# Hybrid retention and gated convolution block with RMS normalisation and output projection

A Trainium2 kernel in Tile, and a series of changes to it. Each change is traced through the code, then its result is given.

The kernel transposes 512 tokens of width 2048 into channel-major tiles, splits fp32 values into high and low float32r parts, and multiplies the parts, leaving out low times low, on the tensor engine into PSUM. `pieces` is a list of weight slices; `run` loads them on the sync queue, splits them on the scalar and vector engines, and calls each piece's `use`, then takes one entry of `background`. The K and first V projections use plain accumulation, the 40 `group_s` projections use a seven-product block scheme whose products are evacuated into the single tile `ev` and recombined by `combine`, and results go to DRAM tiles such as `gate_d`, `v_d` and `ret_d`. Retention runs as background steps between the convolution up-projection pieces, after which the branches are merged and projected out. Tile derives the waits from tile accesses in program order, and pools are opened and closed by phase so that their bytes can be reused.

## The inputs

The reference program's inputs, by name, type and shape:

~~~text
x: float32 [1, 512, 2048]
norm_gain: float32 [1, 2048]
w_in: float32 [1, 2048, 12288]
decay_logit_fwd: float32 [1, 8]
decay_logit_bwd: float32 [1, 8]
ret_gn_gain: float32 [1, 1024]
conv_w: float32 [1, 3, 1024]
w_branch: float32 [1, 2, 1024, 2048]
w_out: float32 [1, 2048, 2048]
final_gain: float32 [2048]
~~~

## The kernel

This version passes the check below.

~~~python
from contextlib import ExitStack
import numpy as np
import concourse.bass as bass
import concourse.tile as tile
from concourse import mybir
from concourse.masks import make_identity
from concourse._compat import with_exitstack
F32 = mybir.dt.float32
F32R = mybir.dt.float32r
I32 = mybir.dt.int32
AF = mybir.ActivationFunctionType
ALU = mybir.AluOpType
PSUM = bass.MemoryType.PSUM
P = 128
S = 512
D = 2048
H = 8
KT = D // P
NT = S // P
BW = 1024
EPS = 1e-6
TW = S + (NT - 1) * P
OFF = (NT - 1) * P
@with_exitstack
def hybrid_block_kernel(
    ctx: ExitStack,
    tc: tile.TileContext,
    x: bass.AP,
    norm_gain: bass.AP,
    w_in: bass.AP,
    logit_f: bass.AP,
    logit_b: bass.AP,
    gn_gain: bass.AP,
    conv_w: bass.AP,
    w_branch: bass.AP,
    w_out: bass.AP,
    final_gain: bass.AP,
    rope: bass.AP,
    out: bass.AP,
):
    nc = tc.nc
    xs = x[0].rearrange("(t p) d -> t p d", p=P)
    outs = out[0].rearrange("(t p) d -> t p d", p=P)
    const = ctx.enter_context(tc.tile_pool(name="const", bufs=1))
    big = ctx.enter_context(tc.tile_pool(name="big", bufs=1))
    tpp = ctx.enter_context(tc.tile_pool(name="tp", bufs=3, reuse_waits="tile"))
    WF = 7 * 256
    dr = ctx.enter_context(tc.tile_pool(name="dr", bufs=1, space=bass.MemoryType.DRAM))
    psx = ExitStack()
    pools = {"ps": psx.enter_context(tc.tile_pool(name="psA", bufs=2, space=PSUM))}
    def acc_tile():
        return pools["ps"].tile([P, 2, S], F32, name="acc", tag="acc")
    def T():
        return tpp.tile([P, 2, S], F32, name="T", tag="T")
    warm = const.tile([P, 1], F32, name="warm")
    nc.gpsimd.memset(warm, 0.0)
    nc.scalar.activation(warm, warm, AF.Copy)
    ident = const.tile([P, P], F32, name="ident")
    make_identity(nc, ident)
    NG, GG, CW = KT, BW // P, 3 * BW // P
    NROW = GG + CW
    colp = const.tile([P, NG + NROW], F32, name="colp")
    lg = const.tile([P, 2, H], F32, name="lg")
    XC = D // S
    ssx = const.tile([P, NT, XC], F32, name="ssx")
    gate_d = dr.tile([2, KT, P, S], F32, name="gate_d")
    ret_d = dr.tile([GG, P, S], F32, name="ret_d")
    conv_d = dr.tile([GG, P, S], F32, name="conv_d")
    m1_d = dr.tile([KT, P, S], F32, name="m1_d")
    k_d = dr.tile([H, P, S], F32, name="k_d")
    q_d = dr.tile([H, P, S], F32, name="q_d")
    g_d = dr.tile([H, P, S], F32, name="g_d")
    v_d = dr.tile([H // 2, P, NT * 2 * P], F32, name="v_d")
    a21_d = dr.tile([2, KT // 2, P, 256], F32R, name="a21_d")
    hx = ExitStack()
    rsx = ExitStack()
    rsp = rsx.enter_context(tc.tile_pool(name="rsp", bufs=1, side="right", reuse_waits="tile"))
    rsrow = rsp.tile([P, S], F32, name="rsrow")
    rs2row = rsp.tile([P, S], F32, name="rs2row")
    rot = rsp.tile([P, 2, S], F32, name="rot")
    pools["wp"] = hx.enter_context(tc.tile_pool(name="wp", bufs=3, side="right", reuse_waits="tile"))
    RS = -8192.0
    def rsqrt_col(pool, a, y, t):
        nc.vector.tensor_scalar(
            y.bitcast(I32), a.bitcast(I32), -0.5, float(0x5F3759DF), op0=ALU.mult, op1=ALU.add
        )
        s = 1.0
        for _ in range(3):
            nc.vector.scalar_tensor_tensor(t, y, a, y, op0=ALU.mult, op1=ALU.mult)
            nc.vector.scalar_tensor_tensor(y, t, -3.0 * s * s, y, op0=ALU.add, op1=ALU.mult)
            s *= -2.0 * s * s
        assert s == RS
    pieces = []
    fin = {}
    state = {"loaded": 0, "split": 0, "used": 0, "full": False, "banks": 0, "limit": 0}
    def pin(ins):
        if not state["full"]:
            tc.keep_in_program_order(ins)
    def load(pc, lo=0, hi=None):
        a, b = pc["dims"]
        if lo == 0:
            pc["F"] = pools["wp"].tile([P, pools.get("WF", WF)], F32, name="raw", tag="raw", bufs=3)
            pc["raw"] = pc["F"][:, : a * b].rearrange("p (a b) -> p a b", a=a)
        pin(nc.sync.dma_start(out=pc["raw"][:, lo:hi], in_=pc["src"][:, lo:hi]))
    def split(pc, lo=0, hi=None):
        a, b = pc["dims"]
        if lo == 0:
            fl = []
            for n, k in (("whi", 3), ("wlo", 2)):
                if pc.get("last", 8) < 8 - k:
                    fl.append(fin[n][pc["last"]])
                else:
                    fl.append(pools["wp"].tile([P, pools.get("WF", WF)], F32R, name=n, tag=n, bufs=k))
            if pc.get("forms"):
                sums(pc)
                pc["w"] = fl
                split_to(fl[0], fl[1], pc["F"])
                return
            pc["w"] = [f[:, : a * b].rearrange("p (a b) -> p a b", a=a) for f in fl]
        split_to(pc["w"][0][:, lo:hi], pc["w"][1][:, lo:hi], pc["raw"][:, lo:hi])
    def sums(pc):
        f = pc["F"]
        low = f[:, 0:512].rearrange("p (r c x) -> p r c x", r=2, c=2)
        b12 = f[:, 512:1024].rearrange("p (r c x) -> p r c x", r=2, c=2)[:, :, 1, :]
        s = f[:, 1024:].rearrange("p (f r x) -> p f r x", f=3, r=2)
        b21, b22 = low[:, :, 0, :], low[:, :, 1, :]
        diag = bass.AP(b22.tensor, b22.offset, [b22.ap[0], [256, 2], [384, 2], [1, P]])
        both21 = b21.unsqueeze(2).broadcast_to([P, 2, 2, P])
        nc.vector.tensor_tensor(s[:, 0:2].rearrange("p f r x -> p r f x"), diag, both21, op=ALU.add)
        nc.vector.tensor_tensor(b21, s[:, 1], b22, op=ALU.add)
        nc.vector.tensor_tensor(s[:, 2], b21, b12, op=ALU.add)
    def split_to(hi, lo, src):
        pin(nc.scalar.activation(hi, src, AF.Copy))
        pin(nc.vector.tensor_tensor(lo, src, hi.bitcast(F32), op=ALU.subtract))
    def mm3(acc, l, r, start, stop, **kw):
        (lh, ll), (rh, rl) = l, r
        pin(nc.tensor.matmul(acc, lh, rh, start=start, stop=False, **kw))
        pin(nc.tensor.matmul(acc, lh, rl, start=False, stop=False, **kw))
        pin(nc.tensor.matmul(acc, ll, rh, start=False, stop=stop, **kw))
    background = []
    def split_upto(n):
        while state["split"] < min(n, state["limit"]):
            split(pieces[state["split"]])
            state["split"] += 1
    def run(upto):
        while state["used"] < upto:
            i = state["used"]
            while state["loaded"] < min(i + 4, state["limit"]):
                load(pieces[state["loaded"]])
                state["loaded"] += 1
            split_upto(i + (3 if i >= XC - 1 else 1))
            pieces[i]["use"](pieces[i])
            state["used"] += 1
            if background:
                for f in background.pop(0):
                    f()
    win = w_in[0].rearrange("(k p) c -> p k c", p=P)
    def group(src, nk, rhs, post, mid=None, ahead=None):
        st = {}
        for q in range(nk // 4):
            def use(pc, q=q):
                if q == 0:
                    st["acc"] = acc_tile()
                    if ahead:
                        ahead()
                wh, wl = pc["w"]
                first = bool(mid) and q == 0
                for n in range(8):
                        j, k = (n % 2, n // 2) if first else (n // 4, n % 4)
                        kt = 4 * q + k
                        c = slice(j * P, (j + 1) * P)
                        for t, r in rhs(kt):
                            mm3(
                                st["acc"][:, j, t : t + r.shape[2]],
                                (wh[:, k, c], wl[:, k, c]),
                                (r[:, 0], r[:, 1]),
                                kt == 0,
                                kt == nk - 1,
                                skip_group_check=True,
                            )
                        if n == 1 and mid:
                            mid(q)
                if q == nk // 4 - 1:
                    post(st["acc"])
            pieces.append({"dims": (4, 256), "src": src[:, 4 * q : 4 * q + 4, :], "use": use})
    def group_s(src, post):
        st = {}
        order = [
            ("b11", "d4", 0), ("b12", "a11", 1), ("u", "a22", 2), ("b22", "a12", 3),
            ("z", "a7", 4), ("w", "d6", 5), ("v", "a1", 6),
        ]
        for q in range(KT // 4):
            def use(pc, q=q):
                if q == 0:
                    tiles = [fin["p7"].tile([P, 2, 256], F32, name="acc", tag="acc") for _ in order]
                    st["acc"] = tiles if state["banks"] else [tiles[i] for i in (4, 5, 6, 2, 3, 0, 1)]
                    state["banks"] += 1
                for n, (b, a, place) in enumerate(order):
                    acc = st["acc"][n]
                    for r in range(2):
                        wh, wl = [weight_form(w, b, r) for w in pc["w"]]
                        x = token_form(a, q + 4 * r)
                        first, last = q == 0 and r == 0, q == KT // 4 - 1 and r == 1
                        nc.tensor.matmul(acc, wh, x, start=first, stop=False, skip_group_check=True)
                        nc.tensor.matmul(acc[:, 1, :], wl, x[:, 0], start=False, stop=last, skip_group_check=True)
                    if q == KT // 4 - 1:
                        nc.scalar.activation(EV()[:, :, place, :], acc, AF.Copy)
                if q == KT // 4 - 1:
                    sum_parts()
                    if pc.get("defer"):
                        state["defer"] = lambda: post(combine())
                    else:
                        post(combine())
            rows = src.rearrange("p (i q) c -> p i q c", q=4)[:, :, q, :]
            pieces.append({"dims": (4, 256), "src": rows, "use": use, "forms": True})
    def EV():
        return fin["ev"]
    def sum_parts():
        e = EV()
        nc.gpsimd.dma_start(out=e[:, 0, 0:7, :], in_=e[:, 1, 0:7, :], accum_op=ALU.add)
    def weight_form(w, name, r):
        at = {"v": 0, "b22": 128, "b11": 512, "b12": 640}
        if name in at:
            o = 256 * r + at[name]
        else:
            o = 1024 + 256 * "zuw".index(name) + 128 * r
        return w[:, o : o + 128]
    def token_form(name, j):
        if name in ("a11", "a12", "a22"):
            return h_part(j + 8 * (name[2] == "1"), 256 * (name[1] == "2"))
        i = ("d6", "d4", "a1", "a7").index(name)
        return part["forms"][j % 4][:, :, j // 4, i, :]
    def combine():
        e = EV()[:, 0]
        t = T()
        flat = t.rearrange("p j (i s) -> p (j i) s", i=2)
        s, back = e[:, 0:2, :], e[:, 3, :]
        back = bass.AP(back.tensor, back.offset, [back.ap[0], [-256, 2], [1, 256]])
        nc.vector.tensor_tensor(flat[:, 1:3, :], s, e[:, 2:4, :], op=ALU.add)
        nc.vector.tensor_tensor(s, s, back, op=ALU.subtract)
        m1 = e[:, 6:7, :].broadcast_to([P, 2, 256])
        nc.vector.tensor_tensor(s, s, m1, op=ALU.add)
        nc.vector.tensor_tensor(flat[:, 0:4:3, :], s, e[:, 4:6, :], op=ALU.add)
        return t
    def token_forms(j):
        f4 = T().rearrange("p k (i s) -> p (k i) s", i=2)
        add = lambda o, x: nc.vector.tensor_tensor(o, x[:, 0].bitcast(F32), x[:, 1].bitcast(F32), op=ALU.add)
        for n, (kt, t) in enumerate(((8 + j, 0), (8 + j, 256))):
            add(f4[:, n], h_part(kt, t))
        add(f4[:, 2:4].rearrange("p i s -> p (i s)"), h1[:, :, j, :])
        g = T().rearrange("p k (i s) -> p (k i) s", i=2)
        a21 = f4[:, 1:2, :].broadcast_to([P, 2, 256])
        nc.vector.tensor_tensor(g[:, 0:2, :], a21, f4[:, 0:4:3, :], op=ALU.subtract)
        nc.vector.tensor_tensor(g[:, 2, :], f4[:, 0, :], g[:, 1, :], op=ALU.subtract)
        nc.vector.tensor_tensor(g[:, 3, :], f4[:, 2, :], g[:, 2, :], op=ALU.subtract)
        fm = part["forms"][j % 4]
        split_to(fm[:, 0, j // 4], fm[:, 1, j // 4], g)
    def group_tok(src, post):
        st = {}
        for q in range(KT // 4):
            def use(pc, q=q):
                if q == 0:
                    st["acc"] = acc_tile()
                wh, wl = pc["w"]
                av = st["acc"].rearrange("p b (u c) -> p (b u) c", u=2)
                for t in range(NT):
                    for k in range(4):
                        kt = 4 * q + k
                        c = slice(t % 2 * P, (t % 2 + 1) * P)
                        x = h_part(kt, t // 2 * 256)
                        mm3(
                            av[:, t, :],
                            (x[:, 0, c], x[:, 1, c]),
                            (wh[:, k, :], wl[:, k, :]),
                            kt == 0 and t % 2 == 0,
                            kt == KT - 1,
                            skip_group_check=True,
                        )
                if q == KT // 4 - 1:
                    post(st["acc"])
            pieces.append({"dims": (4, 256), "src": src[:, 4 * q : 4 * q + 4, :], "use": use})
    h1 = big.tile([P, 2, KT // 2, S], F32R, name="h1", tag="h1")
    h00 = big.tile([P, 2, KT // 2, 256], F32R, name="h00", tag="h00")
    hold = {}
    def h_part(kt, t):
        j = kt % 8
        if kt < 8:
            return h1[:, :, j, t : t + 256]
        return (hold["h10"] if t else h00)[:, :, j, :]
    def h_rows(kt):
        if kt < 8:
            return [(0, h1[:, :, kt, :])]
        return [(0, h_part(kt, 0)), (256, h_part(kt, 256))]
    part = {}
    rps = {}
    def tmp(n="tmp"):
        return rps["sb"].tile([P, S], F32, name=n, tag="tmp", bufs=5)
    xst = ExitStack()
    xp = xst.enter_context(tc.tile_pool(name="xp", bufs=2, side="right", reuse_waits="tile"))
    rows = xp.tile([NROW, P], F32, name="rows", bufs=1)
    grow = xp.tile([NG, P], F32, name="grow", bufs=1)
    nc.scalar.dma_start(out=grow, in_=norm_gain[0].rearrange("(a p) -> a p", p=P))
    lraw = xp.tile([P, 2, H], F32, name="lraw", bufs=1)
    onesf = const.tile([P, P], F32, name="onesf")
    nc.gpsimd.memset(onesf, 1.0 / P)
    xb = [xp.tile([P, 2, NT, S], F32, name=f"xb{i}", tag="xb") for i in range(2)]
    xc = [xb[c // 2][:, c % 2] for c in range(XC)]
    def load_x(c, lo=0, hi=S):
        for t in range(NT):
            pin(nc.sync.dma_start(out=xc[c][:, t, lo:hi], in_=xs[t][:, c * S + lo : c * S + hi]))
    def split_k(k):
        if k % 2:
            split(pieces[0], k - 1, k + 1)
    def transpose_x(c, then=None):
        for k in range(NT):
            kt = c * NT + k
            pt = xps.tile([P, S], F32, name="xtp")
            for t in range(NT):
                pin(nc.tensor.transpose(pt[:, t * P : (t + 1) * P], xc[c][:, t, k * P : (k + 1) * P], ident))
            g = colp[:, kt : kt + 1]
            for t, o in h_rows(kt):
                pin(nc.scalar.activation(o[:, 0], pt[:, t : t + o.shape[2]], AF.Copy, scale=g))
            for t, o in h_rows(kt):
                pin(
                    nc.vector.scalar_tensor_tensor(
                        o[:, 1], pt[:, t : t + o.shape[2]], g, o[:, 0].bitcast(F32), op0=ALU.mult, op1=ALU.subtract
                    )
                )
            if then:
                then(k)
    def square_x(c):
        for t in range(NT):
            junk = xp.tile([P, S], F32, name="junk", tag="junk")
            pin(nc.scalar.activation(junk, xc[c][:, t, :], AF.Square, accum_out=ssx[:, t, c : c + 1]))
    def mid_x(q):
        if q < XC - 1:
            transpose_x(q + 1)
            split_upto(q + 2)
            square_x(q)
    def rms_x():
        a = const.tile([P, NT], F32, name="msx")
        nc.vector.tensor_reduce(a, ssx, axis=mybir.AxisListType.X, op=ALU.add)
        nc.vector.tensor_scalar(a, a, 1.0 / D, EPS, op0=ALU.mult, op1=ALU.add)
        rs = const.tile([P, NT], F32, name="rsx")
        for t in range(NT):
            c = slice(t, t + 1)
            rsqrt_col(const, a[:, c], rs[:, c], ssx[:, t, 0:1])
        nc.vector.tensor_scalar(rs, rs, 1.0 / RS, None, op0=ALU.mult)
        sp = xps.tile([P, S], F32, name="xtp")
        tt = T()
        for t in range(NT):
            b = tt[:, 0, t * P : t * P + P]
            nc.vector.tensor_scalar(b[:, :P], onesf, rs[:, t : t + 1], None, op0=ALU.mult)
            nc.tensor.transpose(sp[:, t * P : (t + 1) * P], b[:, :P], ident)
        nc.vector.tensor_scalar(rsrow, sp, float(P), None, op0=ALU.mult)
        nc.vector.tensor_tensor(rs2row, rsrow, rsrow, op=ALU.mult)
        for i in range(2):
            nc.vector.tensor_tensor(rot[:, i, :], rot[:, i, :], rsrow, op=ALU.mult)
        return rs
    def log_decays():
        l16 = lraw.rearrange("p a h -> p (a h)")
        t = T()[:, 0, :]
        u, z, z2, pz, w = [t[:, 16 * i : 16 * i + 16] for i in range(5)]
        nc.vector.tensor_scalar(u, l16, -1.0, None, op0=ALU.mult)
        nc.vector.tensor_tensor(u, u, l16, op=ALU.min)
        nc.scalar.activation(u, u, AF.Exp)
        nc.vector.tensor_scalar(w, u, 2.0, None, op0=ALU.add)
        nc.vector.reciprocal(w, w)
        nc.vector.tensor_tensor(z, u, w, op=ALU.mult)
        nc.vector.tensor_tensor(z2, z, z, op=ALU.mult)
        nc.vector.tensor_scalar(pz, z2, 1.0 / 19, None, op0=ALU.mult)
        for k in range(8, 0, -1):
            nc.vector.scalar_tensor_tensor(pz, pz, 1.0 / (2 * k + 1), z2, op0=ALU.add, op1=ALU.mult)
        nc.vector.scalar_tensor_tensor(pz, pz, 1.0, z, op0=ALU.add, op1=ALU.mult)
        nc.vector.tensor_scalar(w, l16, 0.0, None, op0=ALU.min)
        nc.vector.scalar_tensor_tensor(
            lg.rearrange("p a h -> p (a h)"), pz, -2.0, w, op0=ALU.mult, op1=ALU.add
        )
        nc.vector.tensor_scalar(lg[:, 1, :], lg[:, 1, :], -1.0, None, op0=ALU.mult)
    brs = {}
    heads = {}
    def both(row):
        return row.unsqueeze(1).broadcast_to([P, 2, S])
    def pair(d, i):
        return d[2 * i : 2 * i + 2].rearrange("d p s -> p d s")
    def rotary_post(d, i):
        def post(acc):
            if "rs" not in rps:
                rps["rs"] = rms_x()
            sw = T()
            r = T() if acc.tensor.name.startswith("acc") else acc
            nc.scalar.activation(sw[0:64], acc[64:128], AF.Copy)
            nc.scalar.activation(sw[64:128], acc[0:64], AF.Copy)
            nc.vector.tensor_tensor(r, acc, both(rot[:, 0, :]), op=ALU.mult)
            nc.vector.tensor_tensor(sw, sw, both(rot[:, 1, :]), op=ALU.mult)
            nc.vector.tensor_tensor(r, r, sw, op=ALU.add)
            nc.gpsimd.dma_start(out=pair(d, i), in_=r)
        return post
    def v_post(i):
        def post(acc):
            v = T().rearrange("p a b -> p (a b)")
            av = acc.rearrange("p b (u c) -> p (b u) c", u=2)
            for t in range(NT):
                nc.scalar.activation(v[:, t * 256 : t * 256 + 256], av[:, t, :], AF.Copy, scale=rps["rs"][:, t : t + 1])
            nc.gpsimd.dma_start(out=v_d[i], in_=v)
        return post
    def g_post(i):
        def post(t):
            nc.vector.tensor_tensor(t, t, both(rsrow), op=ALU.mult)
            sg = T()
            nc.scalar.activation(sg, t, AF.Sigmoid)
            for j in range(2):
                c = colp[:, NG + 2 * i + j : NG + 2 * i + j + 1]
                nc.vector.scalar_tensor_tensor(sg[:, j], t[:, j], c, sg[:, j], op0=ALU.mult, op1=ALU.mult)
            nc.gpsimd.dma_start(out=pair(g_d, i), in_=sg)
        return post
    SCALE = float(np.float32(P) ** np.float32(-0.5))
    def decay_table(h):
        tb = rps["sb"].tile([P, TW], F32, name="tb", bufs=1)
        dist = rps["dist"]
        nc.vector.tensor_scalar(tb, dist, lg[:, 1, h : h + 1], None, op0=ALU.mult)
        nc.vector.scalar_tensor_tensor(tb, dist, lg[:, 0, h : h + 1], tb, op0=ALU.mult, op1=ALU.min)
        nc.scalar.activation(tb, tb, AF.Exp)
        heads[h]["tb"] = tb
    def score(h, m):
        hd = heads[h]
        (qh, ql), (kh, kl) = hd["q"], hd["k"]
        sp = rps["p"].tile([P, S], F32, name="sp", tag="sp")
        c = slice(m * P, (m + 1) * P)
        mm3(sp, (kh[:, c], kl[:, c]), (qh, ql), True, True)
        s = tmp()
        o0 = OFF - m * P
        nc.vector.scalar_tensor_tensor(s, sp, SCALE, hd["tb"][:, o0 : o0 + S], op0=ALU.mult, op1=ALU.mult)
        sh = rps["sb"].tile([P, S], F32R, name="sh", bufs=3)
        sl = rps["sb"].tile([P, S], F32R, name="sl", bufs=3)
        split_to(sh, sl, s)
        hd["s", m] = (sh, sl)
    def outp(h, m):
        hd = heads[h]
        if m == 0:
            hd["o"] = rps["p"].tile([P, S], F32, name="op", tag="op")
        vh, vl = hd["v"]
        mm3(hd["o"], (vh[:, m, h % 2, :], vl[:, m, h % 2, :]), hd["s", m], m == 0, m == NT - 1)
    def square(h):
        hd = heads[h]
        sq = tmp()
        nc.scalar.activation(sq, hd["o"], AF.Square)
        sh = rps["sb"].tile([P, S], F32R, name="sh", bufs=3)
        sl = rps["sb"].tile([P, S], F32R, name="sl", bufs=3)
        nc.vector.tensor_copy(sh, sq)
        nc.vector.tensor_tensor(sl, sq, sh.bitcast(F32), op=ALU.subtract)
        hd["sq"] = (sh, sl)
    def rms_o(h):
        hd = heads[h]
        sh, sl = hd["sq"]
        mp = rps["p"].tile([P, S], F32, name="sp", tag="sp")
        ones = rps["ones"]
        nc.tensor.matmul(mp, ones, sh, start=True, stop=False)
        nc.tensor.matmul(mp, ones, sl, start=False, stop=True)
        a = tmp()
        nc.vector.tensor_scalar(a, mp, EPS, None, op0=ALU.add)
        y = tmp()
        nc.scalar.activation(y, a, AF.Ln)
        nc.scalar.activation(y, y, AF.Exp, scale=-0.5)
        hd["a"], hd["y"] = a, y
    def finish(h):
        hd = heads[h]
        a, y = hd["a"], hd["y"]
        t = tmp()
        nc.vector.scalar_tensor_tensor(t, y, -0.5, y, op0=ALU.mult, op1=ALU.mult)
        nc.vector.tensor_tensor(t, t, a, op=ALU.mult)
        nc.vector.scalar_tensor_tensor(y, t, 1.5, y, op0=ALU.add, op1=ALU.mult)
        nc.vector.tensor_tensor(y, hd["o"], y, op=ALU.mult)
        nc.vector.tensor_tensor(y, y, hd["g"], op=ALU.mult)
        nc.gpsimd.dma_start(out=ret_d[h], in_=y)
    def fetch(i):
        v = T()
        nc.gpsimd.dma_start(out=v.rearrange("p a b -> p (a b)"), in_=v_d[i])
        heads[2 * i, "v"] = v
    def split_v(i):
        sb = rps["sb"]
        v = heads[2 * i, "v"].rearrange("p a (t e) -> p (a t) e", t=4)
        hi = sb.tile([P, NT, 2, P], F32R, name="vh", bufs=1)
        lo = sb.tile([P, NT, 2, P], F32R, name="vl", bufs=1)
        split_to(hi.rearrange("p t j e -> p (t j) e"), lo.rearrange("p t j e -> p (t j) e"), v)
        for h in (2 * i, 2 * i + 1):
            heads.setdefault(h, {})["v"] = (hi, lo)
    def fetch_head(h):
        hd = heads.setdefault(h, {})
        for n, d in (("k", k_d), ("q", q_d)):
            hd[n + "f"] = rps["sb"].tile([P, S], F32, name="st", tag="st", bufs=3)
            nc.gpsimd.dma_start(out=hd[n + "f"], in_=d[h])
    def split_head(h):
        hd = heads[h]
        for n in ("k", "q"):
            hi = rps["sb"].tile([P, S], F32R, name=n + "h")
            lo = rps["sb"].tile([P, S], F32R, name=n + "l")
            split_to(hi, lo, hd[n + "f"])
            hd[n] = (hi, lo)
    def fetch_g(h):
        heads[h]["g"] = rps["sb"].tile([P, S], F32, name="g", tag="g", bufs=1)
        nc.gpsimd.dma_start(out=heads[h]["g"], in_=g_d[h])
    def retention_program():
        L = lambda f, *v: (lambda: f(*v))
        steps = [[] for _ in range(6 * (H // 2) + 3)]
        for i in range(H // 2):
            a, b = 2 * i, 2 * i + 1
            own = [
                [L(split_v, i), L(split_head, a), L(decay_table, a), L(fetch_head, b)],
                [L(score, a, 0), L(score, a, 1)],
                [L(outp, a, 0), L(outp, a, 1), L(score, a, 2), L(score, a, 3), L(fetch_g, a)],
                [L(outp, a, 2), L(outp, a, 3), L(square, a), L(split_head, b), L(decay_table, b)],
                [L(score, b, 0), L(score, b, 1), L(rms_o, a)] + ([L(fetch, i + 1), L(fetch_head, a + 2)] if b + 1 < H else []),
                [L(outp, b, 0), L(outp, b, 1), L(score, b, 2), L(score, b, 3), L(finish, a), L(fetch_g, b)],
                [L(outp, b, 2), L(outp, b, 3), L(square, b)],
                [L(rms_o, b)],
                [L(finish, b)],
            ]
            for k, s in enumerate(own):
                steps[6 * i + k] += s
        n = 22
        return [sum(steps[k * len(steps) // n : (k + 1) * len(steps) // n], []) for k in range(n)]
    hTf = h_rows
    def cols(base, i):
        return win[:, :, base + 256 * i : base + 256 * i + 256]
    for i in range(4):
        kp = rotary_post(k_d, i)
        if i == 0:
            kl = lambda acc, kp=kp: background.extend([[], [lambda: kp(acc)]])
            group(cols(BW, i), KT, hTf, kl, mid_x)
        else:
            group(cols(BW, i), KT, hTf, kp)
    for i in range(2):
        group_tok(cols(2 * BW, i), v_post(i))
    n_a = len(pieces)
    wb = [w_branch[0, n].rearrange("(k p) c -> p k c", p=P) for n in range(2)]
    def gate_post(i):
        n, d = i // 8, i % 8
        def post(t):
            nc.vector.tensor_tensor(t, t, both(rsrow), op=ALU.mult)
            nc.scalar.activation(t, t, AF.Sigmoid)
            nc.gpsimd.dma_start(out=pair(gate_d[n], d), in_=t)
        return post
    cs = {}
    def conv_posts(i):
        def cc_post(t):
            cs["u"] = t
        def cx_post(t):
            u = cs["u"]
            nc.vector.tensor_tensor(u, u, t, op=ALU.mult)
            nc.vector.tensor_tensor(u, u, both(rs2row), op=ALU.mult)
            y = cs["y"] = t
            for j in range(2):
                col = [colp[:, NG + GG + k * GG + 2 * i + j : NG + GG + k * GG + 2 * i + j + 1] for k in range(3)]
                nc.scalar.activation(y[:, j, :], u[:, j, :], AF.Copy, scale=col[1])
                nc.vector.scalar_tensor_tensor(
                    y[:, j, 1:S], u[:, j, 0 : S - 1], col[0], y[:, j, 1:S], op0=ALU.mult, op1=ALU.add
                )
                nc.vector.scalar_tensor_tensor(
                    y[:, j, 0 : S - 1], u[:, j, 1:S], col[2], y[:, j, 0 : S - 1], op0=ALU.mult, op1=ALU.add
                )
        def cb_post(t):
            y = cs["y"]
            nc.vector.tensor_tensor(t, t, y, op=ALU.mult)
            nc.vector.tensor_tensor(t, t, both(rsrow), op=ALU.mult)
            cs["y"] = t
        def cg_post(t):
            nc.vector.tensor_tensor(t, t, both(rsrow), op=ALU.mult)
            y = cs["y"]
            nc.vector.tensor_tensor(y, t, y, op=ALU.mult)
            nc.scalar.activation(t, t, AF.Sigmoid)
            nc.vector.tensor_tensor(t, t, y, op=ALU.mult)
            nc.gpsimd.dma_start(out=conv_d[2 * i : 2 * i + 2].rearrange("d p s -> p d s"), in_=t)
        return ((1, cc_post), (2, cx_post), (0, cb_post), (3, cg_post))
    others = [(cols(0, i), rotary_post(q_d, i)) for i in range(4)] + [(cols(3 * BW, i), g_post(i)) for i in range(4)]
    others += [(cols(8 * BW, i), gate_post(i)) for i in list(range(8, 16)) + list(range(8))]
    for i in range(BW // 256):
        for n, (off, post) in enumerate(conv_posts(i)):
            group_s(cols((4 + off) * BW, i), post)
            for _ in range((1, 2, 1, 2)[n]):
                group_s(*others.pop(0))
    assert not others
    pieces[-1]["defer"] = True
    n_s = len(pieces)
    mT = []
    ms = {}
    def load_gate(i):
        g = T()
        nc.gpsimd.dma_start(out=g, in_=pair(gate_d[1], i))
        ms["g", i] = g
    def conv_up_post(i):
        def post(acc):
            t = ms["g", i]
            nc.vector.tensor_tensor(t, acc, t, op=ALU.mult)
            nc.gpsimd.dma_start(out=pair(m1_d, i), in_=t)
        return post
    def slot(n, i):
        return rps["stg"][:, n, i % 2]
    def load_merge(i):
        nc.gpsimd.dma_start(out=slot(0, i), in_=pair(gate_d[0], i))
        nc.gpsimd.dma_start(out=slot(1, i), in_=pair(m1_d, i))
    def ret_up_post(i):
        def post(acc):
            t = slot(0, i)
            nc.vector.tensor_tensor(t, acc, t, op=ALU.mult)
            nc.vector.tensor_tensor(t, t, slot(1, i), op=ALU.add)
            k = slice(2 * i, 2 * i + 2)
            split_to(mT[0][:, k, :], mT[1][:, k, :], t)
            if i + 2 < D // 256:
                load_merge(i + 2)
        return post
    def up_group(n, i, post):
        c = slice(i * 256, (i + 1) * 256)
        if n == 1:
            ahead = lambda: load_gate(i)
            group(wb[n][:, :, c], BW // P, lambda kt: brs[n](kt), post, ahead=ahead)
        else:
            group(wb[n][:, :, c], BW // P, lambda kt: brs[n](kt), post)
    for n in range(2):
        up_group(1, n, conv_up_post(n))
    for i in range(2, 4):
        group_tok(cols(2 * BW, i), v_post(i))
        up_group(1, i, conv_up_post(i))
    for i in range(4, 8):
        up_group(1, i, conv_up_post(i))
    n_r = len(pieces)
    for i in range(D // 256):
        up_group(0, i, ret_up_post(i))
    n_up = len(pieces)
    def load_branch(n, i):
        d = (ret_d, conv_d)[n]
        t = T()
        nc.gpsimd.dma_start(out=t, in_=pair(d, i))
        k = slice(2 * i, 2 * i + 2)
        hi, lo = (bt[i][:, 0], bt[i][:, 1]) if n else (rps["br0"][:, 0, k, :], rps["br0"][:, 1, k, :])
        split_to(hi, lo, t)
    wo = w_out[0].rearrange("(k p) c -> p k c", p=P)
    NE = D // S
    def out_tile(e, t, acc, c0=0, w=S):
        c = slice(e * S + c0, e * S + c0 + w)
        y = fin["y"][t]
        nc.vector.tensor_tensor(y[:, c], acc, y[:, c], op=ALU.add)
        i = e + (c0 > 0)
        junk = fin["pool"].tile([P, S], F32, name="junk", tag="junk", bufs=1)
        nc.scalar.activation(junk[:, :w], y[:, c], AF.Square, accum_out=fin["ss"][:, t, i : i + 1])
        a = fin["a"][:, t : t + 1]
        if c.stop < D:
            nc.vector.tensor_scalar(a, fin["ss"][:, t, i : i + 1], 1.0 / D, EPS if i == 0 else a, op0=ALU.mult, op1=ALU.add)
            nc.gpsimd.tensor_tensor(y[:, c], y[:, c], fin["g"][:, c], op=ALU.mult)
            return
        nc.vector.tensor_scalar(a, fin["ss"][:, t, i : i + 1], 1.0 / D, a, op0=ALU.mult, op1=ALU.add)
        rs = fin["rs"][:, t : t + 1]
        rsqrt_col(fin["pool"], a, rs, fin["t"][:, t : t + 1])
        def put(lo, hi):
            nc.sync.dma_start(out=outs[t][:, lo:hi], in_=y[:, lo:hi])
        k = [0, 384, 768, 1280, D]
        nc.scalar.activation(y[:, k[0] : k[1]], y[:, k[0] : k[1]], AF.Copy, scale=rs)
        put(k[0], k[1])
        nc.vector.tensor_scalar(y[:, k[2] : k[3]], y[:, k[2] : k[3]], rs, None, op0=ALU.mult)
        put(k[2], k[3])
        nc.scalar.activation(y[:, k[1] : k[2]], y[:, k[1] : k[2]], AF.Copy, scale=rs)
        put(k[1], k[2])
        nc.vector.scalar_tensor_tensor(y[:, c], y[:, c], rs, fin["g"][:, c], op0=ALU.mult, op1=ALU.mult)
        nc.vector.tensor_scalar(y[:, k[3] : c.start], y[:, k[3] : c.start], rs, None, op0=ALU.mult)
        put(k[3], k[4])
    def out_group(e):
        st, cut = {}, []
        last = e == NE - 1
        for q in range(KT // 2):
            def use(pc, q=q):
                if q == 0 and not last:
                    pool = fin["ps2"] if e % 2 == 0 else pools["ps"]
                    st["acc"] = [pool.tile([P, 2, S], F32, name="acc", tag="acc") for _ in range(2)]
                st[q] = pc["w"]
                if not last:
                    for t in range(NT):
                        for k in range(2):
                            kt = 2 * q + k
                            c = slice(t * P, (t + 1) * P)
                            mm3(
                                st["acc"][t // 2][:, t % 2, :],
                                (mT[0][:, kt, c], mT[1][:, kt, c]),
                                (pc["w"][0][:, k, :], pc["w"][1][:, k, :]),
                                kt == 0,
                                kt == KT - 1,
                            )
                    if q == KT // 2 - 1:
                        for t in range(NT):
                            out_tile(e, t, st["acc"][t // 2][:, t % 2, :])
                elif q == KT // 2 - 1:
                    for t in range(NT):
                        c = slice(t * P, (t + 1) * P)
                        w = S if t < NT - 1 else S // 2
                        for b in range(S // w):
                            acc = acc_tile()
                            f = slice(b * w, (b + 1) * w)
                            for kt in range(KT):
                                wh, wl = st[kt // 2]
                                mm3(
                                    acc[:, 0, :w],
                                    (mT[0][:, kt, c], mT[1][:, kt, c]),
                                    (wh[:, kt % 2, f], wl[:, kt % 2, f]),
                                    kt == 0,
                                    kt == KT - 1,
                                )
                            out_tile(e, t, acc[:, 0, :w], b * w, w)
            pc = {"dims": (2, S), "src": wo[:, 2 * q : 2 * q + 2, e * S : (e + 1) * S], "use": use}
            if last:
                pc["last"] = q
            cut.append(pc)
        return cut
    NX = 5
    cuts = [out_group(e) for e in range(NE)]
    for e in range(NE - 1):
        for q, pc in enumerate(cuts[e]):
            pieces.append(pc)
            if e == NE - 2 and 1 <= q <= NX:
                pieces.append(cuts[-1][q - 1])
    pieces.extend(cuts[-1][NX:])
    state["limit"] = n_s
    h10x = ExitStack()
    h10p = h10x.enter_context(tc.tile_pool(name="h10", bufs=1, reuse_waits="tile"))
    hold["h10"] = h10p.tile([P, 2, KT // 2, 256], F32R, name="h10")
    load_x(0, 0, S // 2)
    load(pieces[0], 0, 2)
    load_x(0, S // 2, S)
    load(pieces[0], 2, 4)
    state["loaded"] = 1
    ps_x = tc.tile_pool(name="xps", bufs=4, space=PSUM)
    xps = ps_x.__enter__()
    for _ in range(3):
        cp = xps.tile([P, S], F32, name="xtp")
        for t in range(NT):
            pin(nc.tensor.transpose(cp[:, t * P : (t + 1) * P], ident, ident))
    cp = xps.tile([P, S], F32, name="xtp")
    pin(nc.tensor.transpose(cp[:, :NG], grow, ident[:NG, :NG]))
    pin(nc.vector.tensor_copy(colp[:, :NG], cp[:, :NG]))
    for c in range(1, XC):
        load_x(c)
        if c < XC - 1:
            load(pieces[c])
            state["loaded"] += 1
    transpose_x(0, split_k)
    state["split"] = 1
    pin(nc.sync.dma_start(out=rot, in_=rope.rearrange("a p s -> p a s")))
    for i, src in enumerate((logit_f, logit_b)):
        pin(nc.sync.dma_start(out=lraw[:, i, :], in_=src[0:1, :].broadcast_to([P, H])))
    pin(nc.sync.dma_start(out=rows[0:GG, :], in_=gn_gain[0].rearrange("(a p) -> a p", p=P)))
    pin(nc.sync.dma_start(out=rows[GG:, :], in_=conv_w[0].rearrange("j (a p) -> (j a) p", p=P)))
    run(XC - 1)
    split_upto(XC + 1)
    square_x(XC - 1)
    run(XC)
    state["full"] = True
    run(XC + 1)
    cp = xps.tile([P, S], F32, name="xtp")
    nc.tensor.transpose(cp[:, :NROW], rows, ident[:NROW, :NROW])
    nc.vector.tensor_copy(colp[:, NG:], cp[:, :NROW])
    log_decays()
    ps_x.__exit__(None, None, None)
    xst.close()
    for z in range(2):
        nc.gpsimd.dma_start(out=a21_d[z].rearrange("j p s -> p j s"), in_=hold["h10"][:, z])
    fms = ExitStack()
    fm = [
        fms.enter_context(tc.tile_pool(name=f"fm{i}", bufs=1, side="right", reuse_waits="tile")).tile(
            [P, 2, 2, 4, 256], F32R, name="fm"
        )
        for i in (3, 2, 1, 0)
    ]
    part["forms"] = fm[::-1]
    for j in range(KT // 2):
        background.extend([[lambda j=j: token_forms(j)], []])
    run(n_a)
    while background:
        for f in background.pop(0):
            f()
    psx.close()
    h10x.close()
    with tc.tile_pool(name="p7", bufs=8, space=PSUM) as p7:
        fin["p7"] = p7
        lr = ctx.enter_context(tc.tile_pool(name="lr", bufs=1, reuse_waits="tile"))
        fin["ev"] = lr.tile([P, 2, 7, 256], F32, name="ev", tag="h10", padded_shape=[P, 2, 8, 256])
        run(n_s)
    fms.close()
    hx.close()
    pools["ps"] = ctx.enter_context(tc.tile_pool(name="psR", bufs=2, space=PSUM))
    pools["wp"] = ctx.enter_context(tc.tile_pool(name="wpR", bufs=3, reuse_waits="tile"))
    pools["WF"] = 1024
    bbx = ExitStack()
    bb = bbx.enter_context(tc.tile_pool(name="bb", bufs=1, reuse_waits="tile"))
    bt = [bb.tile([P, 2, 2, S], F32R, name=f"b{i}") for i in range(4)]
    brs[1] = lambda kt: [(0, bt[kt // 2][:, :, kt % 2, :])]
    state["limit"] = len(pieces)
    for _ in range(3):
        load(pieces[state["loaded"]])
        state["loaded"] += 1
    for i in range(4):
        load_branch(1, i)
    split_upto(n_s + 2)
    state["defer"]()
    rsx.close()
    hold["h10"] = lr.tile([P, 2, KT // 2, 256], F32R, name="h10", tag="h10")
    for z in range(2):
        nc.gpsimd.dma_start(out=hold["h10"][:, z], in_=a21_d[z].rearrange("j p s -> p j s"))
    ret = ExitStack()
    rps["sb"] = ret.enter_context(tc.tile_pool(name="ret", bufs=2, side="right", reuse_waits="tile"))
    rps["p"] = ret.enter_context(tc.tile_pool(name="rps", bufs=2, space=PSUM))
    dist = rps["dist"] = rps["sb"].tile([P, TW], F32, name="dist", bufs=1)
    ones = rps["ones"] = rps["sb"].tile([P, P], F32R, name="ones", bufs=1)
    nc.vector.tensor_copy(ones, onesf)
    nc.gpsimd.iota(dist, pattern=[[1, TW]], base=-OFF, channel_multiplier=-1, allow_small_or_imprecise_dtypes=True)
    fetch(0)
    fetch_head(0)
    background.extend(retention_program())
    run(n_r - 2)
    while background:
        for f in background.pop(0):
            f()
    br0 = rps["br0"] = big.tile([P, 2, GG, S], F32R, name="br0", tag="h1")
    brs[0] = lambda kt: [(0, br0[:, :, kt, :])]
    rps["stg"] = big.tile([P, 2, 2, 2, S], F32, name="stg", tag="h00")
    for i in range(2):
        load_merge(i)
    for i in range(4):
        load_branch(0, i)
    run(n_r)
    ret.close()
    bbx.close()
    mp = ctx.enter_context(tc.tile_pool(name="mp", bufs=1, side="right", reuse_waits="tile"))
    mTb = mp.tile([P, 2, KT, S], F32R, name="mT")
    mT.extend([mTb[:, 0], mTb[:, 1]])
    run(n_up)
    fp = ctx.enter_context(tc.tile_pool(name="fin", bufs=1, reuse_waits="tile"))
    fin["pool"] = fp
    fin["ps2"] = ctx.enter_context(tc.tile_pool(name="ps2", bufs=2, space=PSUM))
    y = big.tile([P, NT, D], F32, name="y", tag="h1")
    fin["y"] = [y[:, t] for t in range(NT)]
    fin["g"] = big.tile([P, D], F32, name="fgain", tag="h00")
    wx = lr.tile([P, 4, 1024], F32R, name="whi", tag="h10")
    fin["whi"] = [wx[:, i] for i in range(4)] + [fp.tile([P, 1024], F32R, name="whi4")]
    fin["wlo"] = [tpp.tile([P, 1024], F32R, name="wlo", tag="T") for _ in range(3)]
    fin["wlo"] += [fp.tile([P, 1024], F32R, name=f"wlo{i}") for i in range(3)]
    fin["ss"] = fp.tile([P, NT, NE + 1], F32, name="fss")
    for n in ("a", "rs", "t"):
        fin[n] = fp.tile([P, NT], F32, name=f"f{n}")
    nc.gpsimd.dma_start(out=fin["g"], in_=final_gain.partition_broadcast(P))
    nc.gpsimd.tensor_scalar(fin["g"], fin["g"], 1.0 / RS, None, op0=ALU.mult)
    for t in range(NT):
        nc.gpsimd.dma_start(out=fin["y"][t], in_=xs[t])
    run(len(pieces))
_INS = [
    "x", "norm_gain", "w_in", "decay_logit_fwd", "decay_logit_bwd", "ret_gn_gain",
    "conv_w", "w_branch", "w_out", "final_gain",
]
_OUTS = [((1, 512, 2048), "float32")]
def _rope():
    inv = np.float32(10000.0) ** (-np.arange(0, P, 2, dtype=np.float32) / np.float32(P))
    ang = inv[:, None] * np.arange(S, dtype=np.float32)[None, :]
    c, s = np.cos(ang), np.sin(ang)
    return np.stack([np.concatenate([c, c]), np.concatenate([-s, s])]).astype(np.float32)
def kernel(**inputs):
    import concourse.bacc as _bacc
    import concourse.tile as _tile
    from concourse import mybir as _mybir
    from concourse.bass_utils import run_bass_kernel_spmd as _run
    nc = _bacc.Bacc("TRN2", target_bir_lowering=False, num_devices=1)
    given = [np.ascontiguousarray(inputs[n]) for n in _INS] + [_rope()]
    arrays, args = {}, []
    for name, a in zip(_INS + ["rope"], given):
        arrays[f"in_{name}_dram"] = a
        args.append(nc.dram_tensor(f"in_{name}_dram", a.shape, _mybir.dt.from_np(a.dtype), kind="ExternalInput").ap())
    for i, (shape, dtype) in enumerate(_OUTS):
        dt = _mybir.dt.from_np(np.dtype(dtype))
        args.append(nc.dram_tensor(f"out_{i}_dram", shape, dt, kind="ExternalOutput").ap())
    with _tile.TileContext(nc) as tc:
        hybrid_block_kernel(tc, *args)
    r = _run(nc, [arrays], core_ids=[0])
    got = tuple(r.results[0][f"out_{i}_dram"] for i in range(len(_OUTS)))
    return got[0]
~~~

## The check

Each version is built for the chip and then run in the instruction-level simulator with its race detector on. The run must end, and the outputs must be finite and agree with the reference within bounds. A version can fail by a data race (a PSUM bank conflict among them), a semaphore race, a deadlock, NaN or inf, wrong values, a read of memory that it has not written, or a refusal by the build. The simulator fills memory that was never written with NaN and refuses most reads of bytes that still belong to an earlier tile. Tile gives a tile its slot at its first write; tiles of one tag take their slots in the order in which the code first writes them, while other ready work may be reordered; a deadlock over slots is found when the kernel is built.

## Change 1, to the kernel above

~~~diff
--- before.py
+++ after.py
@@ -784,6 +784,10 @@
         run(n_s)
     fms.close()
     hx.close()
+    lr = ctx.enter_context(tc.tile_pool(name="lr", bufs=1, reuse_waits="tile"))
+    hold["h10"] = lr.tile([P, 2, KT // 2, 256], F32R, name="h10", tag="h10")
+    dist = rps["dist"] = lr.tile([P, TW], F32, name="dist", bufs=1)
+    ones = rps["ones"] = lr.tile([P, P], F32R, name="ones", bufs=1)
     pools["ps"] = ctx.enter_context(tc.tile_pool(name="psR", bufs=2, space=PSUM))
     pools["wp"] = ctx.enter_context(tc.tile_pool(name="wpR", bufs=3, reuse_waits="tile"))
     pools["WF"] = 1024
~~~

After hx.close() the change opens a second pool named lr and takes h10, dist and ones tiles from it, while the later lines that assign hold["h10"], dist and ones stay. Two things are to be checked: whether both lr pools fit in SBUF beside wpR, bb and ret, and whether each later use of ev, h10, dist and ones reaches a tile that has been written.

Both `lr` pools are entered into `ctx`, which closes at the kernel's end, so the first keeps its 16 KB slot of tag `h10`. The second adds 16 KB for `h10`, 3.5 KB for `dist` (896 floats) and 0.5 KB for `ones`. Beside them stand `const` with about 1.4 KB, `big` with 32 + 16, `tp` with 3 × 4, `wpR` with eight tiles of 4 KB and `bb` with four of 8 KB. Per partition that is 1.4 + 48 + 12 + 16 + 20 + 32 + 32 = 161.4 KB.

The Trainium skill's SBUF page gives about 208 KiB usable, so less than 47 KB remain. `ret` still supplies `dist` and `ones` (4), and adds `tb` 3.5, `tmp` 10, `sh` and `sl` 12, `vh` and `vl` 8, `st` 6, the split k and q tiles 16 and `g` 2: 61.5 KB. By then `rsx` and `hx` are closed, and `ret` does not fit.

The tile references hold: `fin["ev"]` names the first pool's tile, and the names rebound later are written before use. The build stops at placing `ret`.

Verdict: the build refuses it.

Result: the version was refused by the build.

~~~text
ValueError: Not enough space for pool "ret" with 61.5 kb per partition, max_allocated=0 in MemoryType.SB. There was 46.4375 kb per partition left
  Pool allocated at kernel.py:811
  line 881, in kernel: hybrid_block_kernel(tc, *args)
~~~

## Change 2, to the kernel above

~~~diff
--- before.py
+++ after.py
@@ -73,8 +73,7 @@
     v_d = dr.tile([H // 2, P, NT * 2 * P], F32, name="v_d")
     a21_d = dr.tile([2, KT // 2, P, 256], F32R, name="a21_d")
     hx = ExitStack()
-    rsx = ExitStack()
-    rsp = rsx.enter_context(tc.tile_pool(name="rsp", bufs=1, side="right", reuse_waits="tile"))
+    rsp = hx.enter_context(tc.tile_pool(name="rsp", bufs=1, side="right"))
     rsrow = rsp.tile([P, S], F32, name="rsrow")
     rs2row = rsp.tile([P, S], F32, name="rs2row")
     rot = rsp.tile([P, 2, S], F32, name="rot")
@@ -208,7 +207,7 @@
                 if q == KT // 4 - 1:
                     sum_parts()
                     if pc.get("defer"):
-                        state["defer"] = lambda: post(combine())
+                        background.append([lambda: post(combine())])
                     else:
                         post(combine())
             rows = src.rearrange("p (i q) c -> p i q c", q=4)[:, :, q, :]
@@ -779,11 +778,15 @@
     h10x.close()
     with tc.tile_pool(name="p7", bufs=8, space=PSUM) as p7:
         fin["p7"] = p7
-        lr = ctx.enter_context(tc.tile_pool(name="lr", bufs=1, reuse_waits="tile"))
-        fin["ev"] = lr.tile([P, 2, 7, 256], F32, name="ev", tag="h10", padded_shape=[P, 2, 8, 256])
+        ev = fms.enter_context(tc.tile_pool(name="ev", bufs=1, side="right", reuse_waits="tile"))
+        fin["ev"] = ev.tile([P, 2, 7, 256], F32, name="ev")
         run(n_s)
     fms.close()
     hx.close()
+    lr = ctx.enter_context(tc.tile_pool(name="lr", bufs=1, reuse_waits="tile"))
+    hold["h10"] = lr.tile([P, 2, KT // 2, 256], F32R, name="h10", tag="h10")
+    dist = rps["dist"] = lr.tile([P, TW], F32, name="dist", bufs=1)
+    ones = rps["ones"] = lr.tile([P, P], F32R, name="ones", bufs=1)
     pools["ps"] = ctx.enter_context(tc.tile_pool(name="psR", bufs=2, space=PSUM))
     pools["wp"] = ctx.enter_context(tc.tile_pool(name="wpR", bufs=3, reuse_waits="tile"))
     pools["WF"] = 1024
@@ -792,22 +795,16 @@
     bt = [bb.tile([P, 2, 2, S], F32R, name=f"b{i}") for i in range(4)]
     brs[1] = lambda kt: [(0, bt[kt // 2][:, :, kt % 2, :])]
     state["limit"] = len(pieces)
-    for _ in range(3):
-        load(pieces[state["loaded"]])
-        state["loaded"] += 1
     for i in range(4):
         load_branch(1, i)
-    split_upto(n_s + 2)
-    state["defer"]()
-    rsx.close()
-    hold["h10"] = lr.tile([P, 2, KT // 2, 256], F32R, name="h10", tag="h10")
+    while background:
+        for f in background.pop(0):
+            f()
     for z in range(2):
         nc.gpsimd.dma_start(out=hold["h10"][:, z], in_=a21_d[z].rearrange("j p s -> p j s"))
     ret = ExitStack()
     rps["sb"] = ret.enter_context(tc.tile_pool(name="ret", bufs=2, side="right", reuse_waits="tile"))
     rps["p"] = ret.enter_context(tc.tile_pool(name="rps", bufs=2, space=PSUM))
-    dist = rps["dist"] = rps["sb"].tile([P, TW], F32, name="dist", bufs=1)
-    ones = rps["ones"] = rps["sb"].tile([P, P], F32R, name="ones", bufs=1)
     nc.vector.tensor_copy(ones, onesf)
     nc.gpsimd.iota(dist, pattern=[[1, TW]], base=-OFF, channel_multiplier=-1, allow_small_or_imprecise_dtypes=True)
     fetch(0)
~~~

The change moves rsp into hx and ev into fms, queues the last post in background, opens lr after hx.close() with h10, dist and ones, and drops three early loads and splits. Two things are to be checked: whether the last post(combine()) runs while ev and rsrow are still held, and whether the pools open together in each phase fit in SBUF.

The `while background:` loop after `run(n_a)` leaves `background` empty. During `run(n_s)` only the piece with `"defer"`, the last one before `n_s`, appends to it. In `run`, `if background:` follows `pieces[i]["use"](pieces[i])` in the same turn, so `post(combine())` is issued inside `run(n_s)`. `fms.close()` and `hx.close()`, which release `ev` and `rsrow`, come after that call, so both are held.

During `run(n_s)` the left side has `const` 1.4, `big` 48 and `tp` 12 KB; the right has `rsp` 8, `wp` 56, `fm` 64 and `ev` 14. The sum is 203.4 of about 208 KB. Later come `lr` 20, `wpR` 32, `bb` 32 and `ret`, which without `dist` and `ones` needs 57.5: with the first 61.4 that is 202.9. At the end `mp` 64 and `fin` about 18 replace `bb` and `ret`, about 196.

The dropped loads and splits are issued by `run` itself, since `state["loaded"]` and `state["split"]` both equal `n_s` there. `h10`, `dist` and `ones` are each written before `run(n_r - 2)`.

Verdict: it passes the check.

Result: the version passed the check.

## Change 3, to the kernel above

~~~diff
--- before.py
+++ after.py
@@ -138,6 +138,8 @@
         pin(nc.tensor.matmul(acc, lh, rl, start=False, stop=False, **kw))
         pin(nc.tensor.matmul(acc, ll, rh, start=False, stop=stop, **kw))
     background = []
+    LATER = 2
+    later = []
     def split_upto(n):
         while state["split"] < min(n, state["limit"]):
             split(pieces[state["split"]])
@@ -151,6 +153,10 @@
             split_upto(i + (3 if i >= XC - 1 else 1))
             pieces[i]["use"](pieces[i])
             state["used"] += 1
+            for x in later:
+                x[0] -= 1
+            while later and later[0][0] < 0:
+                later.pop(0)[1]()
             if background:
                 for f in background.pop(0):
                     f()
@@ -207,10 +213,7 @@
                         nc.scalar.activation(EV()[:, :, place, :], acc, AF.Copy)
                 if q == KT // 4 - 1:
                     sum_parts()
-                    if pc.get("defer"):
-                        state["defer"] = lambda: post(combine())
-                    else:
-                        post(combine())
+                    later.append([LATER, lambda: post(combine())])
             rows = src.rearrange("p (i q) c -> p i q c", q=4)[:, :, q, :]
             pieces.append({"dims": (4, 256), "src": rows, "use": use, "forms": True})
     def EV():
@@ -236,7 +239,7 @@
         flat = t.rearrange("p j (i s) -> p (j i) s", i=2)
         s, back = e[:, 0:2, :], e[:, 3, :]
         back = bass.AP(back.tensor, back.offset, [back.ap[0], [-256, 2], [1, 256]])
-        nc.vector.tensor_tensor(flat[:, 1:3, :], s, e[:, 2:4, :], op=ALU.add)
+        tc.keep_in_program_order(nc.vector.tensor_tensor(flat[:, 1:3, :], s, e[:, 2:4, :], op=ALU.add))
         nc.vector.tensor_tensor(s, s, back, op=ALU.subtract)
         m1 = e[:, 6:7, :].broadcast_to([P, 2, 256])
         nc.vector.tensor_tensor(s, s, m1, op=ALU.add)
@@ -519,7 +522,7 @@
             for k, s in enumerate(own):
                 steps[6 * i + k] += s
         n = 22
-        return [sum(steps[k * len(steps) // n : (k + 1) * len(steps) // n], []) for k in range(n)]
+        return [[]] + [sum(steps[k * len(steps) // n : (k + 1) * len(steps) // n], []) for k in range(n)]
     hTf = h_rows
     def cols(base, i):
         return win[:, :, base + 256 * i : base + 256 * i + 256]
@@ -580,7 +583,6 @@
             for _ in range((1, 2, 1, 2)[n]):
                 group_s(*others.pop(0))
     assert not others
-    pieces[-1]["defer"] = True
     n_s = len(pieces)
     mT = []
     ms = {}
@@ -798,7 +800,8 @@
     for i in range(4):
         load_branch(1, i)
     split_upto(n_s + 2)
-    state["defer"]()
+    while later:
+        later.pop(0)[1]()
     rsx.close()
     hold["h10"] = lr.tile([P, 2, KT // 2, 256], F32R, name="h10", tag="h10")
     for z in range(2):
~~~

The change puts each group_s post in the list later, runs it two pieces on, keeps combine's first add in program order, and starts the retention steps one piece later. Two things are to be checked: whether each combine() reads ev before the next group's evacuations overwrite it, and whether the post left after run(n_s) is drained while ev and rsrow are still held.

A group's last piece k appends an entry with the count 2. `run` decrements after each use: 1 after k, 0 after k+1, -1 after k+2, where `later[0][0] < 0` holds and `combine()` is issued. The next group writes `EV()[:, :, place, :]` only at its `q == KT // 4 - 1`, piece k+4. All of `combine`'s reads therefore precede those writes in program order, and Tile makes the writes wait for them. The list never holds two entries, so posts and their `T()` tiles keep their order.

The last of the 40 groups appends in the final turn of `run(n_s)`, where its count falls to 1. `while later:` issues it after `split_upto(n_s + 2)`. `ev` lies in `lr`, which `ctx` keeps, and the next tile of tag `h10` is first written by the later `a21_d` copies. `rsrow` lies in `rsp`, released by `rsx.close()` on the following line. Both are held.

Retention now has 23 entries; `run(n_r - 2)` takes 22, and the loop behind it takes the last before `load_branch(0, i)`.

Verdict: it passes the check.

Result: the version passed the check.

## Change 4, on top of change 2

~~~diff
--- before.py
+++ after.py
@@ -517,8 +517,7 @@
             ]
             for k, s in enumerate(own):
                 steps[6 * i + k] += s
-        n = 22
-        return [sum(steps[k * len(steps) // n : (k + 1) * len(steps) // n], []) for k in range(n)]
+        return steps
     hTf = h_rows
     def cols(base, i):
         return win[:, :, base + 256 * i : base + 256 * i + 256]
~~~

The change makes retention_program return its 27 steps one by one in place of packing them into 22 entries. Two things are to be checked: whether fetch(2) and fetch(3) come after the v_post calls that write their v_d rows, and whether the steps left after run(n_r - 2) are all issued before load_branch(0, i) reads ret_d.

Counted from `n_s`, the pieces are two `up_group` pairs (0 to 3), `group_tok` 2 (4 to 7), a pair (8, 9), `group_tok` 3 (10 to 13) and five pairs (14 to 23). `v_post(2)` is issued in piece 7 and `v_post(3)` in piece 13. `fetch(i + 1)` sits in step 6i + 4, and `run` now pops step j after piece j. `fetch(2)` thus follows piece 10 and `fetch(3)` piece 16, each behind its writer; Tile orders the DMAs through the accesses of `v_d`. `v_d[0]` and `v_d[1]` were written before `n_a`.

`run(n_r - 2)` uses 22 pieces and pops steps 0 to 21. Five remain: 22 to 26, with `finish(6)` in step 23 and `finish(7)` in step 26. The `while background:` loop issues all five before `br0` is made and before `load_branch(0, i)` reads `ret_d`. All eight rows have their write earlier in program order, and the reads wait for it.

The order of the steps among themselves is that of the flattened list, so the tiles of `g`, `sh`, `sl` and `tmp` are requested in the same sequence.

Verdict: it passes the check.

Result: the version passed the check.

## Change 5, to the kernel above

~~~diff
--- before.py
+++ after.py
@@ -488,38 +488,46 @@
     def fetch_head(h):
         hd = heads.setdefault(h, {})
         for n, d in (("k", k_d), ("q", q_d)):
-            hd[n + "f"] = rps["sb"].tile([P, S], F32, name="st", tag="st", bufs=3)
+            hd[n + "f"] = rps["sb"].tile([P, S], F32, name="st", tag="st", bufs=2)
             nc.gpsimd.dma_start(out=hd[n + "f"], in_=d[h])
     def split_head(h):
         hd = heads[h]
         for n in ("k", "q"):
-            hi = rps["sb"].tile([P, S], F32R, name=n + "h")
-            lo = rps["sb"].tile([P, S], F32R, name=n + "l")
+            hi = rps["sb"].tile([P, S], F32R, name=n + "h", bufs=1)
+            lo = rps["sb"].tile([P, S], F32R, name=n + "l", bufs=1)
             split_to(hi, lo, hd[n + "f"])
             hd[n] = (hi, lo)
     def fetch_g(h):
         heads[h]["g"] = rps["sb"].tile([P, S], F32, name="g", tag="g", bufs=1)
         nc.gpsimd.dma_start(out=heads[h]["g"], in_=g_d[h])
+    def open_branch():
+        br0 = rps["br0"] = big.tile([P, 2, GG, S], F32R, name="br0", tag="h1")
+        brs[0] = lambda kt: [(0, br0[:, :, kt, :])]
+        for i in range(2):
+            load_branch(0, i)
     def retention_program():
         L = lambda f, *v: (lambda: f(*v))
-        steps = [[] for _ in range(6 * (H // 2) + 3)]
-        for i in range(H // 2):
-            a, b = 2 * i, 2 * i + 1
+        steps = [[] for _ in range(3 * H + 5)]
+        for h in range(H):
+            i = h // 2
             own = [
-                [L(split_v, i), L(split_head, a), L(decay_table, a), L(fetch_head, b)],
-                [L(score, a, 0), L(score, a, 1)],
-                [L(outp, a, 0), L(outp, a, 1), L(score, a, 2), L(score, a, 3), L(fetch_g, a)],
-                [L(outp, a, 2), L(outp, a, 3), L(square, a), L(split_head, b), L(decay_table, b)],
-                [L(score, b, 0), L(score, b, 1), L(rms_o, a)] + ([L(fetch, i + 1), L(fetch_head, a + 2)] if b + 1 < H else []),
-                [L(outp, b, 0), L(outp, b, 1), L(score, b, 2), L(score, b, 3), L(finish, a), L(fetch_g, b)],
-                [L(outp, b, 2), L(outp, b, 3), L(square, b)],
-                [L(rms_o, b)],
-                [L(finish, b)],
+                [L(split_head, h), L(decay_table, h)] + ([L(fetch_head, h + 1)] if h + 1 < H else []),
+                [L(score, h, 0), L(score, h, 1)],
+                [L(score, h, 2), L(score, h, 3), L(fetch_g, h)],
+                [L(outp, h, 0), L(outp, h, 1)],
+                [L(outp, h, 2), L(outp, h, 3), L(square, h)],
+                [],
+                [L(rms_o, h)],
+                [L(finish, h)],
             ]
+            if h % 2 == 0:
+                own[1].insert(0, L(split_v, i))
+            elif h + 1 < H:
+                own[1].append(L(fetch, i + 1))
             for k, s in enumerate(own):
-                steps[6 * i + k] += s
-        n = 22
-        return [sum(steps[k * len(steps) // n : (k + 1) * len(steps) // n], []) for k in range(n)]
+                steps[3 * h + k] = s + steps[3 * h + k] if k == 3 else steps[3 * h + k] + s
+        steps[17].insert(0, open_branch)
+        return steps
     hTf = h_rows
     def cols(base, i):
         return win[:, :, base + 256 * i : base + 256 * i + 256]
~~~

The change reschedules retention per head over 29 steps, cuts the buffers of st and the split k and q tiles, and adds open_branch at step 17. Two things are to be checked: whether the slots of g, sh and sl can be freed by work independent of the tiles awaiting them, and whether both br0 tiles take h1's slot only after its last read.

`g` has one slot. `fetch_g(h + 1)` stands in step 3h + 5, while `finish(h)`, the last reader of g(h), stands in step 3h + 7. The fetch waits for that read, whose inputs were fetched at step 3h + 2 or earlier, so none depends on g(h + 1). For `sh` and `sl`, with three slots, a head asks four times in `score` and once in `square`. `score(h, 2)` and `score(h, 3)` need two of the slots held by `square(h - 1)`, `score(h, 0)` and `score(h, 1)`, which `rms_o(h - 1)`, `outp(h, 0)` and `outp(h, 1)` free. `mp` needs an `sp` slot, which the scores free by writing `tmp`, before their `split_to`. Of the five `tmp` slots, `score(h, 2)` and `score(h, 3)` take whichever are free; `finish(h - 2)` in step 3h + 1 frees those of `a`, `y` and `t` of head h - 2. No circle closes.

The last reads of `h1` are in `group_tok` 3, pieces 10 to 13 after `n_s`. `open_branch` runs after piece 17, and `finish(0)` to `finish(3)`, the last of them in step 16, have written `ret_d` rows 0 to 3. The second `br0` comes after the drain; its first write waits for the first tile's splits. `load_branch(0, i)` fills all eight of its blocks, and `brs[0]` is looked up only after `n_r`.

Verdict: it passes the check.

Result: the version passed the check.

## Change 6, on top of change 4

~~~diff
--- before.py
+++ after.py
@@ -528,8 +528,7 @@
             group(cols(BW, i), KT, hTf, kl, mid_x)
         else:
             group(cols(BW, i), KT, hTf, kp)
-    for i in range(2):
-        group_tok(cols(2 * BW, i), v_post(i))
+    group_tok(cols(2 * BW, 0), v_post(0))
     n_a = len(pieces)
     wb = [w_branch[0, n].rearrange("(k p) c -> p k c", p=P) for n in range(2)]
     def gate_post(i):
@@ -616,10 +615,10 @@
             group(wb[n][:, :, c], BW // P, lambda kt: brs[n](kt), post)
     for n in range(2):
         up_group(1, n, conv_up_post(n))
-    for i in range(2, 4):
+    for i in range(1, 4):
         group_tok(cols(2 * BW, i), v_post(i))
-        up_group(1, i, conv_up_post(i))
-    for i in range(4, 8):
+        up_group(1, i + 1, conv_up_post(i + 1))
+    for i in range(5, 8):
         up_group(1, i, conv_up_post(i))
     n_r = len(pieces)
     for i in range(D // 256):
~~~

The change moves the group_tok of v_post(1) from before n_a into the later stretch, so that groups 1 to 3 alternate with the up_group(1, i) pieces. Two things are to be checked: whether fetch(1), fetch(2) and fetch(3) each come after the v_post that writes their v_d rows, and whether hold["h10"] is reloaded from a21_d before the moved group reads it.

Counted from `n_s`, the pieces are now two `up_group` pairs (0 to 3), `group_tok` 1 (4 to 7), a pair (8, 9), `group_tok` 2 (10 to 13), a pair (14, 15), `group_tok` 3 (16 to 19) and four pairs (20 to 27). A `group_tok` calls its post in its last piece, so `v_post(1)`, `v_post(2)` and `v_post(3)` come in pieces 7, 13 and 19.

In the version it starts from, `retention_program` returns one step per entry, and `fetch(i + 1)` is in step 6i + 4. `run` pops step j after piece j: `fetch(1)` is issued after piece 4, three pieces ahead of `v_post(1)`. Tile keeps conflicting accesses in program order, so the later write waits for this read, and the copy takes 128 × 1024 floats of `v_d[1]` that were never written: NaN. `split_v(1)` would take them as V. `fetch(2)` after piece 10 and `fetch(3)` after piece 16 have the same fault, but `fetch(1)` comes first.

`hold["h10"]` is sound: both `a21_d` copies stand before `run(n_r - 2)`, ahead of piece 4.

Verdict: it produces NaN or inf.

Result: the version produced NaN or inf.

~~~text
NonfiniteError: v_d_87 has 131072 nan elements, 100%
~~~
